# Deeper weight prefetch in the third branch-merge stage, with the first half of `w_out` loaded ahead of the output projection

A Trainium2 kernel in raw Bass, reviewed for correctness before it was run.

## The reference

~~~python
import jax, jax.numpy as jnp
from jax import lax
import numpy as np
D_MODEL = 1024
BATCH = 1
SEQ = 256
DEPTH = 2
CTX_LEN = 256
GRID_W = 64
HEAD_DIM = 64
BRANCH_WIDTH = 512
N_BRANCH = 3
CONV_WIDTH = BRANCH_WIDTH
CONV_K = 3
NA_HEADS = BRANCH_WIDTH // HEAD_DIM
NA_WIDTH = NA_HEADS * HEAD_DIM
NA_ROWS_MAX = 8
NA_COLS = 16
NA_QCOL_BLOCK = 16
NA_KCOL_BLOCK = 32
SW_Q_HEADS = BRANCH_WIDTH // HEAD_DIM
SW_KV_HEADS = 2
SW_Q_WIDTH = SW_Q_HEADS * HEAD_DIM
SW_KV_WIDTH = SW_KV_HEADS * HEAD_DIM
SW_WINDOW = 128
SW_BLOCK = 128
ROPE_BASE = 10000.0
ROPE_AXIS_FREQS = HEAD_DIM // 4
N_EXPERTS = 16
EXPERT_FF = 1024
CAPACITY_FACTOR = 2
RMS_EPS = 1e-6
NEG = -1e30
IN_SPLITS = [CONV_WIDTH] * 3 + [NA_WIDTH] * 3 + [SW_Q_WIDTH, SW_KV_WIDTH, SW_KV_WIDTH] + [D_MODEL] * N_BRANCH
IN_WIDTH = 3 * CONV_WIDTH + 3 * NA_WIDTH + SW_Q_WIDTH + 2 * SW_KV_WIDTH + N_BRANCH * D_MODEL
kernel_name = 'hybrid_dit_conv_natten_swa_ec_moe'
def rms_norm(x, g):
    xf = x.astype(jnp.float32)
    y = xf * lax.rsqrt(jnp.mean(xf * xf, axis=-1, keepdims=True) + RMS_EPS)
    return (y * g.astype(jnp.float32)).astype(x.dtype)
def modulate(h, shift, scale):
    return h * (1 + scale) + shift
def split_in(z):
    offs, acc = [], 0
    for s in IN_SPLITS[:-1]:
        acc += s
        offs.append(acc)
    return jnp.split(z, offs, axis=-1)
def heads(t, n):
    return t.reshape(t.shape[0], t.shape[1], n, HEAD_DIM)
def axial_rope(n_tokens):
    t = jnp.arange(n_tokens, dtype=jnp.int32)
    row = (t // GRID_W).astype(jnp.float32)
    col = (t % GRID_W).astype(jnp.float32)
    inv = ROPE_BASE ** (-jnp.arange(ROPE_AXIS_FREQS, dtype=jnp.float32) / ROPE_AXIS_FREQS)
    ang = jnp.concatenate([row[:, None] * inv, col[:, None] * inv], axis=-1)
    return jnp.cos(ang), jnp.sin(ang)
def apply_rope(x, cos, sin):
    xf = x.astype(jnp.float32)
    half = HEAD_DIM // 2
    x1, x2 = xf[..., :half], xf[..., half:]
    cs, sn = cos[None, :, None, :], sin[None, :, None, :]
    return jnp.concatenate([x1 * cs - x2 * sn, x1 * sn + x2 * cs], axis=-1).astype(x.dtype)
def short_conv(u, w):
    return lax.conv_general_dilated(u, w[:, None, :], window_strides=(1,),
                                    padding=((CONV_K // 2, CONV_K // 2),),
                                    dimension_numbers=('NWC', 'WIO', 'NWC'),
                                    feature_group_count=u.shape[-1])
def context_attention(q, k, v, sink):
    B, L, H, Dh = q.shape
    Hk = k.shape[2]
    G = H // Hk
    qg = q.reshape(B, L, Hk, G, Dh)
    s = jnp.einsum('bqkgd,blkd->bkgql', qg, k).astype(jnp.float32) * (Dh ** -0.5)
    if sink is not None:
        sk = jnp.broadcast_to(sink.astype(jnp.float32).reshape(Hk, G, 1, 1), (B, Hk, G, L, 1))
        s = jnp.concatenate([s, sk], axis=-1)
    p = jax.nn.softmax(s, axis=-1)[..., :L].astype(v.dtype)
    o = jnp.einsum('bkgql,blkd->bqkgd', p, v)
    return o.reshape(B, L, H * Dh)
def neighbourhood_attention(q, k, v, kc, vc, rpb):
    B, S, H, Dh = q.shape
    rows = S // GRID_W
    kr = min(NA_ROWS_MAX, rows)
    ncb = GRID_W // NA_QCOL_BLOCK
    scale = Dh ** -0.5
    qcols = np.arange(GRID_W).reshape(ncb, NA_QCOL_BLOCK)
    kstart = np.clip(np.arange(ncb) * NA_QCOL_BLOCK - NA_COLS // 2, 0, GRID_W - NA_KCOL_BLOCK)
    kcols = kstart[:, None] + np.arange(NA_KCOL_BLOCK)
    cstart = np.clip(qcols - NA_COLS // 2, 0, GRID_W - NA_COLS)
    col_ok = (kcols[:, None, :] >= cstart[..., None]) & (kcols[:, None, :] < cstart[..., None] + NA_COLS)
    dcol_idx = np.clip(kcols[:, None, :] - qcols[..., None] + NA_COLS - 1, 0, 2 * NA_COLS - 2)
    qg = q.reshape(B, rows, ncb, NA_QCOL_BLOCK, H, Dh)
    kg = k.reshape(B, rows, GRID_W, H, Dh)
    vg = v.reshape(B, rows, GRID_W, H, Dh)
    n_loc = kr * NA_KCOL_BLOCK
    def row_block(r):
        rs = jnp.clip(r - kr // 2, 0, rows - kr)
        kb = lax.dynamic_slice_in_dim(kg, rs, kr, axis=1)[:, :, kcols]
        vb = lax.dynamic_slice_in_dim(vg, rs, kr, axis=1)[:, :, kcols]
        qb = lax.dynamic_index_in_dim(qg, r, axis=1, keepdims=False)
        s_loc = jnp.einsum('bjqhd,brjkhd->bhjqrk', qb, kb).astype(jnp.float32) * scale
        dr_idx = rs + jnp.arange(kr) - r + NA_ROWS_MAX - 1
        bias = rpb[:, dr_idx[:, None, None, None], dcol_idx[None]]
        bias = bias.transpose(0, 2, 3, 1, 4).astype(jnp.float32)
        s_loc = jnp.where(col_ok[:, :, None, :], s_loc + bias[None], NEG)
        s_loc = s_loc.reshape(B, H, ncb, NA_QCOL_BLOCK, n_loc)
        s_ctx = jnp.einsum('bjqhd,blhd->bhjql', qb, kc).astype(jnp.float32) * scale
        p = jax.nn.softmax(jnp.concatenate([s_loc, s_ctx], axis=-1), axis=-1).astype(v.dtype)
        p_loc = p[..., :n_loc].reshape(B, H, ncb, NA_QCOL_BLOCK, kr, NA_KCOL_BLOCK)
        return (jnp.einsum('bhjqrk,brjkhd->bjqhd', p_loc, vb)
                + jnp.einsum('bhjql,blhd->bjqhd', p[..., n_loc:], vc))
    out = lax.map(row_block, jnp.arange(rows))
    return jnp.moveaxis(out, 0, 1).reshape(B, S, H * Dh)
def window_attention(q, k, v, kc, vc, sink):
    B, S, H, Dh = q.shape
    Hk = k.shape[2]
    G = H // Hk
    L = kc.shape[1]
    nb = S // SW_BLOCK
    span = SW_BLOCK + 2 * SW_WINDOW
    scale = Dh ** -0.5
    pad = ((0, 0), (SW_WINDOW, SW_WINDOW), (0, 0), (0, 0))
    kpad, vpad = jnp.pad(k, pad), jnp.pad(v, pad)
    qall = q.reshape(B, nb, SW_BLOCK, Hk, G, Dh)
    sk = jnp.broadcast_to(sink.astype(jnp.float32).reshape(Hk, G, 1, 1), (B, Hk, G, SW_BLOCK, 1))
    def block(n):
        start = n * SW_BLOCK
        kb = lax.dynamic_slice_in_dim(kpad, start, span, axis=1)
        vb = lax.dynamic_slice_in_dim(vpad, start, span, axis=1)
        qb = lax.dynamic_index_in_dim(qall, n, axis=1, keepdims=False)
        qpos = start + jnp.arange(SW_BLOCK)
        kpos = start - SW_WINDOW + jnp.arange(span)
        ok = (jnp.abs(qpos[:, None] - kpos[None, :]) <= SW_WINDOW) & (kpos[None, :] >= 0) & (kpos[None, :] < S)
        s_loc = jnp.einsum('bqkgd,blkd->bkgql', qb, kb).astype(jnp.float32) * scale
        s_loc = jnp.where(ok, s_loc, NEG)
        s_ctx = jnp.einsum('bqkgd,blkd->bkgql', qb, kc).astype(jnp.float32) * scale
        p = jax.nn.softmax(jnp.concatenate([s_loc, s_ctx, sk], axis=-1), axis=-1).astype(v.dtype)
        return (jnp.einsum('bkgql,blkd->bqkgd', p[..., :span], vb)
                + jnp.einsum('bkgql,blkd->bqkgd', p[..., span:span + L], vc))
    out = lax.map(block, jnp.arange(nb))
    return jnp.moveaxis(out, 0, 1).reshape(B, S, H * Dh)
def merge_branches(outs, gate_logits, w_branch, w_out):
    merged = jax.nn.sigmoid(gate_logits[0]) * (outs[0] @ w_branch[0])
    for i in range(1, N_BRANCH):
        merged = merged + jax.nn.sigmoid(gate_logits[i]) * (outs[i] @ w_branch[i])
    return merged @ w_out
def expert_choice_ffn(h, w_router, w_gate, w_up, w_down):
    B, N, D = h.shape
    cap = CAPACITY_FACTOR * N // N_EXPERTS
    aff = jax.nn.softmax((h @ w_router).astype(jnp.float32), axis=-1)
    gate, idx = lax.top_k(jnp.swapaxes(aff, 1, 2), cap)
    bidx = jnp.arange(B)[:, None, None]
    xe = h[bidx, idx]
    a = jnp.einsum('becd,edf->becf', xe, w_gate)
    u = jnp.einsum('becd,edf->becf', xe, w_up)
    ye = jnp.einsum('becf,efd->becd', jax.nn.silu(a) * u, w_down) * gate[..., None].astype(h.dtype)
    return jnp.zeros_like(h).at[bidx, idx].add(ye)
def setup_inputs(seed: int = 0) -> dict:
    key = jax.random.key(seed)
    ks = jax.random.split(key, 19)
    D = D_MODEL
    def nrm(k, shape, scale):
        return jax.random.normal(k, shape, jnp.float32) * scale
    return {
        'x': nrm(ks[0], (BATCH, SEQ, D), 1.0),
        'c': nrm(ks[1], (BATCH, D), 1.0),
        'ctx': nrm(ks[2], (BATCH, CTX_LEN, D), 1.0),
        'c_ctx': nrm(ks[3], (D,), 1.0),
        'w_ada': nrm(ks[4], (DEPTH, D, 6 * D), 0.5 * D ** -0.5),
        'b_ada': nrm(ks[5], (DEPTH, 6 * D), 0.02),
        'g_mix': 1.0 + nrm(ks[6], (DEPTH, D), 0.02),
        'w_in': nrm(ks[7], (DEPTH, D, IN_WIDTH), D ** -0.5),
        'conv_w': nrm(ks[8], (DEPTH, CONV_K, CONV_WIDTH), CONV_K ** -0.5),
        'na_rpb': nrm(ks[9], (DEPTH, NA_HEADS, 2 * NA_ROWS_MAX - 1, 2 * NA_COLS - 1), 0.1),
        'sw_sink': nrm(ks[10], (DEPTH, SW_Q_HEADS), 0.5),
        'w_branch': nrm(ks[11], (DEPTH, N_BRANCH, BRANCH_WIDTH, D), BRANCH_WIDTH ** -0.5),
        'w_out': nrm(ks[12], (DEPTH, D, D), D ** -0.5),
        'g_ffn': 1.0 + nrm(ks[13], (DEPTH, D), 0.02),
        'w_router': nrm(ks[14], (DEPTH, D, N_EXPERTS), D ** -0.5),
        'w_exp_gate': nrm(ks[15], (DEPTH, N_EXPERTS, D, EXPERT_FF), D ** -0.5),
        'w_exp_up': nrm(ks[16], (DEPTH, N_EXPERTS, D, EXPERT_FF), D ** -0.5),
        'w_exp_down': nrm(ks[17], (DEPTH, N_EXPERTS, EXPERT_FF, D), EXPERT_FF ** -0.5),
        'g_final': 1.0 + nrm(ks[18], (D,), 0.02),
    }
def reference(x, c, ctx, c_ctx, w_ada, b_ada, g_mix, w_in, conv_w, na_rpb, sw_sink, w_branch, w_out,
              g_ffn, w_router, w_exp_gate, w_exp_up, w_exp_down, g_final):
    S = x.shape[1]
    cos, sin = axial_rope(S)
    xc = ctx
    for l in range(DEPTH):
        last = l == DEPTH - 1
        mod = (jax.nn.silu(c) @ w_ada[l] + b_ada[l])[:, None, :]
        mod_c = (jax.nn.silu(c_ctx)[None] @ w_ada[l] + b_ada[l])[:, None, :]
        sh1, sc1, gt1, sh2, sc2, gt2 = jnp.split(mod, 6, axis=-1)
        csh1, csc1, cgt1, csh2, csc2, cgt2 = jnp.split(mod_c, 6, axis=-1)
        h = modulate(rms_norm(x, g_mix[l]), sh1, sc1)
        hc = modulate(rms_norm(xc, g_mix[l]), csh1, csc1)
        a_b, a_c, a_x, na_q, na_k, na_v, sw_q, sw_k, sw_v, ga, gb, gc = split_in(h @ w_in[l])
        ca_b, ca_c, ca_x, cna_q, cna_k, cna_v, csw_q, csw_k, csw_v, cga, cgb, cgc = split_in(hc @ w_in[l])
        kc_na, vc_na = heads(cna_k, NA_HEADS), heads(cna_v, NA_HEADS)
        kc_sw, vc_sw = heads(csw_k, SW_KV_HEADS), heads(csw_v, SW_KV_HEADS)
        o_a = a_b * short_conv(a_c * a_x, conv_w[l])
        o_b = neighbourhood_attention(heads(na_q, NA_HEADS), heads(na_k, NA_HEADS), heads(na_v, NA_HEADS),
                                      kc_na, vc_na, na_rpb[l])
        o_c = window_attention(apply_rope(heads(sw_q, SW_Q_HEADS), cos, sin),
                               apply_rope(heads(sw_k, SW_KV_HEADS), cos, sin),
                               heads(sw_v, SW_KV_HEADS), kc_sw, vc_sw, sw_sink[l])
        x = x + gt1 * merge_branches((o_a, o_b, o_c), (ga, gb, gc), w_branch[l], w_out[l])
        if not last:
            co_a = ca_b * short_conv(ca_c * ca_x, conv_w[l])
            co_b = context_attention(heads(cna_q, NA_HEADS), kc_na, vc_na, None)
            co_c = context_attention(heads(csw_q, SW_Q_HEADS), kc_sw, vc_sw, sw_sink[l])
            xc = xc + cgt1 * merge_branches((co_a, co_b, co_c), (cga, cgb, cgc), w_branch[l], w_out[l])
        x = x + gt2 * expert_choice_ffn(modulate(rms_norm(x, g_ffn[l]), sh2, sc2),
                                        w_router[l], w_exp_gate[l], w_exp_up[l], w_exp_down[l])
        if not last:
            xc = xc + cgt2 * expert_choice_ffn(modulate(rms_norm(xc, g_ffn[l]), csh2, csc2),
                                               w_router[l], w_exp_gate[l], w_exp_up[l], w_exp_down[l])
    return rms_norm(x, g_final)
_drawn_inputs = setup_inputs
def setup_inputs(seed=0):
    import zlib
    import numpy as np
    out = dict(_drawn_inputs(seed))
    spreads = {}
    factors = {'g_mix': 4.159, 'na_rpb': 45.019, 'sw_sink': 8.0, 'g_ffn': 5.275, 'g_final': 8.302}
    for name, (base, spread) in spreads.items():
        noise = np.random.default_rng([zlib.crc32(name.encode()), seed]).standard_normal(out[name].shape)
        drawn = base * np.exp(spread * noise) if base else spread * noise
        out[name] = __import__('jax').numpy.asarray(drawn.astype(out[name].dtype))
    for name, factor in factors.items():
        out[name] = (out[name] * factor).astype(out[name].dtype)
    return out
~~~

## The kernel before

This version passed the check below.

Parts that the change does not touch are left out, as marked.

~~~python
from contextlib import ExitStack
import numpy as np
import concourse.bass as bass
from concourse import mybir
D = 1024
SEQ = 256
CTX = 256
TOK = SEQ + CTX
DEPTH = 2
GRID_W = 64
HD = 64
BW = 512
NE = 16
FF = 1024
CAP = 2 * SEQ // NE
KD = D // 128
KB = BW // 128
NTT = TOK // 128
RPB_R, RPB_C = 15, 31
RPB_REP = 65
NEG = -1e30
EPS = 1e-6
SLOT = 4096
NRING = 8
SLAB = 56280
NWIN = 8
STREAM = [2, 3]
ORDER = [[2, 3, 6, 7, 4, 5, 8, 0, 1], [9, 4, 3, 6, 7, 5, 8, 0, 1, 2]]
NSL = [len(o) for o in ORDER]
NCH = 6 * NE
GATE_AT = [0] + [6 * e - 2 for e in range(1, NE)]
UP_AT = [c + 2 for c in GATE_AT]
DOWN_AT = [6 * e + 8 for e in range(NE - 1)] + [NCH - 2]
CHUNK = {c + h: (e, part, h) for part, first in enumerate((GATE_AT, UP_AT, DOWN_AT)) for e, c in enumerate(first) for h in range(2)}
NBLK = 3
COL = dict(ab=0, ac=512, ax=1024, nq=1536, nk=2048, nv=2560, sq=3072, sk=3584, sv=3712, gate=3840)
# ... lines 37 to 39 left out
def shape_constants():
# ... lines 41 to 63 left out
    slots = np.tile(np.arange(1, CAP + 1, dtype=np.float32), (128, 1))
    flat = [ident, rope.reshape(128, -1), rot, swmask.reshape(128, -1), namask, sel.reshape(128, -1), slots]
    return np.ascontiguousarray(np.concatenate(flat, axis=1))
CONST_W = [128, 512, 128, 512, 256, 256, CAP]
class Step:
    def __init__(self, ac_tile=None, act=None, arrive=None, arrived=None, at=None, b=None, bank=None, before=None, bias=None,
                 bias_before=None, blk=None, br=None, c_tile=None, chunk=None, code=None, col=None, d=None, d_tile=None,
                 dve=None, end=None, expert=None, first=None, gate=None, grp=None, gt_free=None, half=None, hh=None, hts=None,
                 i=None, info=None, k=None, kind=None, kk=None, l=None, layer=None, lg=None, lt=None, lts=None, early=None, turned=None, mods=None, n=None, normalised=None,
                 nk=None, ns=None, ntt=None, o_ready=None, o_ready_need=None, ord=None, out=None, out_tile=None, p=None,
# ... lines 74 to 100 left out
        self.gt_free = gt_free
        self.half = half
        self.hh = hh
        self.hts = hts
# ... lines 105 to 154 left out
class Plan:
# ... lines 156 to 176 left out
    def add(self, kind, **kw):
        s = Step(kind=kind, layer=self.layer, **kw)
        self.steps[self.layer].append(s)
        return s
    def tile(self, act=False, dve=False, bank=None):
# ... lines 182 to 196 left out
        return t
    def load(self, parts, place=None, free=None):
        size = sum(shape[0] * shape[1] for _, shape, _ in parts)
        if place is None:
# ... lines 201 to 209 left out
        if len(self.chunks) >= NWIN:
            before.append(self.chunks[-NWIN])
        self.occupants = [o for o in self.occupants if not (lo <= o[0] and o[1] <= hi)]
        c = Step(n=i, at=lo, arrived=self.arrive[i], before=before, parts=parts, split_end=None, used_tile=None)
        self.occupants.append((lo, hi, c))
        self.chunks.append(c)
        self.add("load", chunk=c)
        return c
    def block(self, chunk, at, width, col, kk, n, src, out, tile, **kw):
        b = Step(b=len(self.blocks), chunk=chunk, at=at, width=width, col=col, kk=kk, n=n, src=src, tile=tile, out=out, **kw)
        self.blocks.append(b)
        chunk.split_end = b.b + 1
        return b
# ... lines 223 to 228 left out
WAHEAD = 2
NWS = WAHEAD + 1
def make_plan():
    P = Plan()
    def finish_block(b):
# ... lines 234 to 237 left out
        if b.out == "v":
            def turn_back():
                b.out_tile = P.tile(dve=True)
                P.add("finish", blk=b)
            P.deferred.append(turn_back)
        elif b.out in ("sk", "sq"):
            def rope():
                b.rot_tile = P.tile(dve=True)
# ... lines 246 to 248 left out
                P.add("finish", blk=b)
            P.deferred.append(rope)
    def emit(atom):
        kind = atom[0]
# ... lines 253 to 263 left out
    def ada(l, c, loaded=None):
        def go():
            halves = loaded or [P.load([(0, (4, 512), ("w_ada", l, 512 * c, 512, 4 * r, 4))]) for r in range(2)]
            v, half = c // 2, c % 2
            mm = P.tile(dve=True)
            for ch in halves:
                ch.used_tile = mm.ready
            s = P.add("ada", l=l, v=v, half=half, chunk=halves, tile=mm)
            def turn():
                s.out = [P.tile(dve=True) for _ in range(2 if v == SC2 else 1)]
                if v != GT2V:
                    P.mods += len(s.out)
                P.add("ada2", l=l, v=v, half=half, out=s.out, tile=mm)
            P.deferred.append(turn)
        return go
    def window_load(l, c):
        return l, c, [P.load([(0, (4, 512), ("w_ada", l, 512 * c, 512, 4 * r, 4))]) for r in range(2)]
    def window_ada(l, c, pieces):
        mm = P.tile(act=True)
        for ch in pieces:
            ch.used_tile = mm.ready
        P.turns += 1
        s = Step(kind="wada", layer=P.layer, l=l, v=c // 2, half=c % 2, chunk=pieces, tile=mm, turned=P.turns)
        if s.v != GT2V:
            P.mods += 1
        return s
    for l in range(DEPTH):
        P.layer = l
        last = l == DEPTH - 1
        NT = SEQ if last else TOK
        P.first_tile = P.tiles
        if l == 0:
            P.add("pre", tile=P.tile(act=True))
# ... lines 297 to 304 left out
        def expert_load(*free, early=early, l=l):
            P.add("expert_load", d=len(early), ns=l, early=free)
            early.append(free)
        turns = [Step(kind="trmod", layer=l, which=0, k=k, ntt=4, tile=P.tile(act=True), mods=P.mods, hts=8 * l + k) for k in range(KD)]
        def col_chunk(name, l=l):
            return [P.load([(0, (8, 256), ("w_in", l, COL[name] + 256 * r, 256))]) for r in range(2)]
        ac_tiles = []
        for name in ("ac", "ax", "ab"):
            ch = col_chunk(name)
            for i in range(KB):
                t = P.tile(act=name == "ac", dve=name != "ac", bank=7 - i if turns else None)
                b = P.block(ch[i // 2], 0, 256, 128 * (i % 2), 8, NT, "h", name, t, i=i)
                if name == "ac":
                    ac_tiles[i:] = [t]
# ... lines 319 to 337 left out
        def qk(br, p, l=l, NT=NT):
            info = Step(br=br, p=p)
            atoms = []
            if br == "na":
                ch = P.load([(0, (8, 128), ("w_in", l, COL["nq"] + 128 * p, 128)),
                             (1024, (8, 128), ("w_in", l, COL["nk"] + 128 * p, 128))])
                for j, (name, n) in enumerate((("nq", NT), ("nk", TOK))):
                    t = None
                    b = P.block(ch, 1024 * j, 128, 0, 8, n, "h", name, None, p=p, info=info)
                    atoms += [("call", (lambda b=b: open_tile(b, dict(act=True, dve=True))))] + ksteps(P, b)
                    def fin(b=b):
                        finish_block(b)
                        info.ready = ("dve_evicted", b.tile.dve)
                    atoms.append(("call", fin))
            else:
                names = (("sk", TOK),) if p == 0 else ()
                names += (("sq", NT),)
                parts = []
                for j, (name, n) in enumerate(names):
                    c = COL["sk"] if name == "sk" else COL["sq"] + 128 * p
                    parts.append((1024 * j, (8, 128), ("w_in", l, c, 128)))
                ch = P.load(parts)
                for j, (name, n) in enumerate(names):
                    b = P.block(ch, 1024 * j, 128, 0, 8, n, "h", name, None, p=p, info=info)
                    atoms += [("call", (lambda b=b: open_tile(b, dict(act=True))))] + ksteps(P, b)
                    atoms.append(("done", b))
            return info, atoms
        def open_tile(b, kw):
            b.tile = P.tile(**kw)
        ch = col_chunk("nv")
        sv = None
        for i in range(KB + 1):
            if i == KB:
                ch = P.load([(0, (8, 128), ("w_in", l, COL["sv"], 128))])
            b = P.block(ch[i // 2] if i < KB else ch, 0, 256 if i < KB else 128, 128 * (i % 2) if i < KB else 0, 8, TOK, "h", "v", P.tile(act=True), i=i)
            run(ksteps(P, b) + [("done", b)])
# ... lines 374 to 376 left out
            sv = b
        def dload(i, d2, at_=(None, None), l=l):
            return (P.load([(0, (8, 256), ("w_in", l, COL["gate"] + D * i + 256 * d2, 256))], at_[0]),
                    P.load([(0, (4, 256), ("w_branch", l * 3 + i, 256 * d2, 256))], at_[1]))
        def dpair(i, d2, loaded, l=l, NT=NT):
            gch, rch = loaded
            atoms = []
            for j in range(2):
                d = 2 * d2 + j
                g = P.block(gch, 0, 256, 128 * j, 8, NT, "h", "gate", None, i=i, d=d)
                atoms += [("call", (lambda b=g: open_tile(b, dict(act=True))))] + ksteps(P, g)
                r = P.block(rch, 0, 256, 128 * j, 4, NT, "o%d" % i, "br", None, i=i, d=d, gate=g)
                def fin_g(b=g):
                    b.gt_free = P.gt_free
                    finish_block(b)
                atoms.append(("call", fin_g))
                atoms += [("call", (lambda b=r: open_tile(b, dict(dve=True))))] + ksteps(P, r)
                def fin_r(b=r):
# ... lines 395 to 400 left out
                    finish_block(b)
                atoms.append(("call", fin_r))
            return atoms
        def attention(br, p, info, fill):
            units = []
            for grp in range(1 if last else 2):
# ... lines 407 to 412 left out
                for hh in range(2):
                    for j in range(2):
                        units.append(Step(br=br, p=p, hh=hh, qt=2 * grp + j, u=P.units + len(units), info=info,
                                          nk=TOK if grp == 0 else CTX, set=st, end=hh == 1 and j == 1, bias=None, layer=l))
                st.end = P.units + len(units)
# ... lines 418 to 430 left out
                n = 0
                while fill and n < per:
                    a = fill.pop(0)
                    emit(a)
                    n += a[0] == "k"
                while fill and fill[0][0] != "k":
                    emit(fill.pop(0))
            for x in units:
                normalise()
                P.add("score", unit=x)
                piece()
                turn()
                P.scored = x
            run(fill)
        def normalise():
            if P.scored:
                P.add("normalise", unit=P.scored)
            if P.lower:
                P.add("o_low", set=P.lower.set)
                P.lower = None
        def turn():
            if P.turned:
                P.add("pv", set=P.turned.set)
                P.lower, P.turned = P.turned, None
            if P.scored:
                P.add("turn", unit=P.scored)
                if P.scored.end:
                    P.turned = P.scored
                P.scored = None
        P.o_need = {0: o_conv}
        info = first_info
        for p in range(KB):
            if p + 1 < KB:
                nxt, atoms = qk("na", p + 1)
            else:
                nxt, atoms = qk("sw", 0)
            sums = dpair(0, p, dload(0, p))
            if p == KB - 1:
                a, b = len(atoms) // 2, KD + 2 + KB + 2
                sums = atoms[:a] + sums[:b] + atoms[a:] + sums[b:]
                atoms = []
            attention("na", p, info, atoms + sums)
            info = nxt
        o_na = P.obs
        na_done = Step(o_ready=("pv_ready", P.sets))
        modulated = []
        def ada_at(c, place, free, l=l):
            halves = [P.load([(0, (4, 512), ("w_ada", l, 512 * c, 512, 4 * r, 4))], place[r], None if modulated else free) for r in range(2)]
            modulated[:] = halves
            return ada(l, c, halves)
        ahead = qk("sw", 1), dload(1, 0)
        for p in range(KB):
            (nxt, atoms), loaded = ahead
            ahead = (qk("sw", p + 2) if p + 2 < KB else (None, [])), dload(1 if p + 1 < KB else 2, (p + 1) % KB)
            sums = dpair(1, p, loaded)
            if last:
                mid = len(sums) // 2
                def modulate(c):
                    return "call", lambda: ada_at(c, (4 * SLOT, 5 * SLOT), na_done)()
                first, second = ((None, 4), (5, 6), (7, 8), (9, None))[p]
                sums = sums[:mid] + [modulate(c) for c in (first,) if c] + sums[mid:] + [modulate(c) for c in (second,) if c]
            attention("sw", p, info, atoms + sums)
            info = nxt
        o_sw = P.obs
        branch_done = Step(used_tile=P.tiles)
        loaded = ahead[1]
        normalise()
        extra = [] if last else [4, 5, 6, 7, 8, 9, 10, 11]
        def modulate():
            if extra:
                ada_at(extra.pop(0), (3 * SLOT, 3 * SLOT + 2048), branch_done)()
        for d2 in range(4):
            atoms = dpair(2, d2, loaded)
            if d2 < 3:
                loaded = dload(2, d2 + 1)
            mid = len(atoms) // 2
            if d2 == 0:
                run(atoms[:1 + KD // 2])
                turn()
                P.scored = None
                run(atoms[1 + KD // 2:1 + KD])
                turn()
                normalise()
                run(atoms[1 + KD:mid])
            else:
                run(atoms[:mid])
            modulate()
            run(atoms[mid:])
            if d2 == 0:
                P.add("gt2_bias", l=l, sets=P.sets)
                if last:
                    expert_load(Step(o_ready=("pv_ready", P.sets)), *modulated)
            modulate()
        P.c_tile = P.tiles
        stage_c_end = P.tiles
        for b in [x for x in P.blocks if x.src[0] == "o" and x.o_ready_need is None]:
            b.o_ready_need = {"o0": o_conv, "o1": o_na, "o2": o_sw}[b.src]
        ns = 1 if last else 2
        ch = [P.load([(0, (8, 512), ("w_out", l, 512 * half, 512))]) for half in range(2)]
        dense_done = Step(used_tile=stage_c_end)
        late = []
        P.add("router_load", c_tile=stage_c_end)
        if last:
            for _ in range(3):
                expert_load(dense_done)
            late = [window_load(l, c) for c in (10, 11)]
            soon = {}
        else:
            soon = {}
            for d, c in ((3, 0), (5, 1)):
                at_ = SLOT * ORDER[l][2 + c]
                soon[d] = ada(l + 1, c, [P.load([(0, (4, 512), ("w_ada", l + 1, 512 * c, 512, 4 * r, 4))], at_ + 2048 * r, dense_done) for r in range(2)])
                soon[d, "c"] = P.chunks[-2:]
            for _ in range(2):
                expert_load(dense_done)
        def turn_x(b):
            P.add("xt", d=b.d, ns=ns, blk=b, tile=P.tile(act=True))
        for d in range(8):
            out_tile = P.tile(dve=True) if d else None
            b = P.block(ch[d // 4], 0, 512, 128 * (d % 4), 8, NT, "m", "out", P.tile(act=True), d=d, ord=8 * l + d)
            steps = ksteps(P, b)
            run(steps[:4])
            if d:
                prior.out_tile = out_tile
                P.add("finish", blk=prior)
            run(steps[4:])
            if d == 0:
                P.add("router_weights", mods=P.mods)
            b.mods = P.mods
            run([("done", b)])
            if d:
                turn_x(prior)
            if d == 4:
                P.add("logits", d=0, ns=ns)
            if d == 5:
                P.add("presquare", d=0, ntt=2 * ns, x_updated=halved)
            if d == 6:
                P.add("presquare", d=1, ntt=2 * ns, x_updated=prior.out_tile.dve)
            if d == 4:
                halved = prior.out_tile.dve
            if d in soon:
                soon[d]()
                expert_load(*soon[d, "c"])
                late.append(window_load(l + 1, len(late) + 2))
            prior = b
        bias_tile = P.tile(dve=True)
        P.add("router_bias", tile=bias_tile)
        prior.out_tile = P.tile(dve=True)
        P.add("finish", blk=prior)
        dense_end = P.tiles
        turn_x(prior)
        P.add("logits", d=1, ns=ns)
        lt, at = P.tile(dve=True), P.tile(dve=True, bank=3)
        late = [window_ada(*a) for a in late]
        P.add("route", ns=ns, l=l, early=late, lt=lt, at=at, code=P.tile(dve=True))
        for c in range(len(early), NSL[l]):
            j = ORDER[l][c]
            if j < STREAM[l]:
                expert_load(*[o for a, b, o in P.occupants if a < SLOT * (j + 1) and SLOT * j < b and o.expert is None])
            else:
                expert_load(Step(used_tile=dense_end))
        m = P.add("moe", ns=ns, tiles=P.tiles,
                  c_tile=stage_c_end, d_tile=dense_end, recent=list(P.recent), act=P.act, dve=P.dve)
        P.occupants = [(SLOT * j, SLOT * (j + 1), Step(expert=l, slot=ORDER[l].index(j))) for j in range(NRING)]
# ... lines 595 to 602 left out
    for l in range(DEPTH):
        out, layer_blocks = [], [s.blk for s in P.steps[l] if s.kind == "k" and s.k == 0]
        ahead = {a.b: c for a, c in zip(layer_blocks[1:], layer_blocks[WAHEAD + 1:])}
        for s in P.steps[l]:
            second = s.kind == "k" and s.blk is layer_blocks[1]
            if s.kind == "k" and s.k == 0 and s.blk.b in ahead and not second:
                out.append(Step(kind="split", layer=l, blk=ahead[s.blk.b]))
            if s.kind == "trmod" and s.k == 0:
                out += [Step(kind="split", layer=l, blk=b) for b in layer_blocks[:2]]
            out.append(s)
            if s.kind == "trmod" and s.k == KD - 1:
                out.append(Step(kind="split", layer=l, blk=layer_blocks[2]))
            if s.kind == "done" and s.blk is layer_blocks[0]:
                out.append(Step(kind="split", layer=l, blk=ahead[layer_blocks[1].b]))
        P.steps[l] = out
    return P
def hybrid_dit_kernel(nc, A, out):
    f32 = mybir.dt.float32
    f32r = mybir.dt.float32r
    ALU = mybir.AluOpType
    ACT = mybir.ActivationFunctionType
    AX = mybir.AxisListType
    P = make_plan()
    ctx = ExitStack()
    with ctx:
        slab = ctx.enter_context(nc.sbuf_tensor("slab", [128, SLAB], f32))
# ... lines 629 to 638 left out
        R_X = region(16384)
        R_RING = region(NRING * 16384)
        R_HT = R_RING + 6 * 16384
        R_WS = region(8192 * NWS)
        R_MRG = region(16384)
        R_PT = region(12288)
        R_P = region(4096)
        R_BIAS = region(2048)
        R_GT = region(2048)
        R_QT = region(2048)
        R_VSW = region(2048)
        X = sb("X", [128, NTT, D], R_X)
# ... lines 651 to 653 left out
        R_O = R_RING + 2 * 16384
        R_Q = R_RING + 4 * 16384
        OH, OL = [], []
        for l, (n, o_at) in enumerate(((TOK, R_O), (SEQ, R_O + 16384))):
            OH.append([sb(f"OH{l}{i}", [128, KB, n], o_at + 32 * n * i, f32r) for i in range(2)])
            OL.append([sb(f"OL{l}{i}", [128, KB, n], o_at + 32 * n * i + 16 * n, f32r) for i in range(2)])
        V = sb("V", [128, NTT, BW], R_Q)
        VS = sb("VS", [128, NTT, 128], R_VSW)
        dup = [sb(f"dup{i}", [128, 2, 2, TOK], R_Q + 8192 + 8192 * i, f32r) for i in range(2)]
        stk = [sb(f"stk{i}", [128, 2, TOK], R_Q + 24576 + 4096 * i, f32r) for i in range(2)]
        AC = sb("AC", [128, KB, TOK], R_Q + 8192)
        U = sb("U", [128, KB, 2, SEQ + 2], R_Q + 16384)
        MH = [sb(f"MH{l}", [128, KD, n], at_, f32r) for l, (n, at_) in enumerate(((TOK, R_Q), (SEQ, R_Q + 16384)))]
        ML = [sb(f"ML{l}", [128, KD, n], at_, f32r) for l, (n, at_) in enumerate(((TOK, R_Q + 16384), (SEQ, R_Q + 24576)))]
        RPBT = [sb(f"RPBT{l}", [8 * RPB_R, RPB_REP, RPB_C], R_O + 16384 + 8192 * l) for l in range(DEPTH)]
        tiled = [nc.dram_tensor(f"rpb_tiled{l}", (8 * RPB_R, RPB_REP * RPB_C), f32, kind="Internal").ap() for l in range(DEPTH)]
        HH = sb("HH", [128, KD, TOK], R_HT, f32r)
        HL = sb("HL", [128, KD, TOK], R_HT + 16384, f32r)
        WH = [sb(f"WH{i}", [128, KD, 128], R_WS + 8192 * i, f32r) for i in range(NWS)]
        WL = [sb(f"WL{i}", [128, KD, 128], R_WS + 8192 * i + 4096, f32r) for i in range(NWS)]
        MRG = [sb(f"MRG{l}", [128, KD, n], R_MRG) for l, n in enumerate((TOK, SEQ))]
        PTL = sb("PTL", [128, 2, 4, SEQ], R_PT)
        PTC = sb("PTC", [128, 2, 2, SEQ], R_PT + 8192)
        PB = [sb(f"PB{i}", [128, TOK], R_P + 2048 * i) for i in range(2)]
        FT = [sb(f"FT{i}", [128, TOK], R_P + 2048 * i) for i in range(2)]
        YT = [sb(f"YT{i}", [128, TOK], R_P + 2048 * i) for i in range(2)]
        CT = sb("CT", [128, 2, SEQ], R_P)
        BIAS = [sb(f"BIAS{i}", [128, SEQ], (R_BIAS if i < 2 else R_PT + 8192) + 1024 * i) for i in range(4)]
        GT = sb("GT", [128, TOK], R_GT)
        QT = sb("QT", [128, TOK], R_QT)
        VT = [sb(f"VT{i}", [128, TOK], at_) for i, at_ in enumerate((R_GT, R_QT))]
        MB = sb("MB", [128, TOK], R_PT + 8192)
        XN = sb("XN", [128, NTT, D], R_MRG)
        XT = [sb(f"XT{l}", [128, KD, n], R_MRG) for l, n in enumerate((TOK, SEQ))]
        WS2 = sb("WS2", [128, KD, 2, NE], R_QT)
        SHW = sb("SHW", [128, KD, 2, NE], R_QT + 1024)
        SQA = sb("SQA", [128, 512], R_BIAS)
        SQD = sb("SQD", [128, NTT, 128], R_GT)
        XG = [sb(f"XG{i}", [128, 512], R_WS + 20480 + 2048 * i) for i in range(2)]
        MBW = [sb(f"MBW{i}", [128, 512], R_PT + 4096 + 2048 * i) for i in range(2)]
        LG = sb("LG", [128, TOK], R_WS + 16384)
        WK = sb("WK", [32, SEQ], R_WS + 18432)
        MASK = sb("MASK", [32, SEQ], R_WS + 19456)
        CUM = sb("CUM", [32, SEQ], R_WS + 20480)
        CODE = sb("CODE", [32, SEQ], R_WS + 21504)
        LGT = sb("LGT", [128, NTT, NE], R_GT)
        CODT = sb("CODT", [128, 2, 2, NE], R_PT + 5120)
        SELP = [sb(f"SELP{i}", [128, 2, 2, 2, CAP], R_WS + 16384 + 1024 * i) for i in range(2)]
        SELG = sb("SELG", [128, 2, 128], R_PT + 4096)
        GT2 = sb("GT2", [128, 512], R_PT + 10240)
        TH = sb("TH", [128, 512], R_PT)
        HID = sb("HID", [128, 512], R_PT + 8192)
        XEP = [[sb(f"XEP{n}{i}", [128, 2, KD * n, CAP], at_) for i, at_ in enumerate((R_P, R_QT))] for n in (1, 2)]
        HIDT = [sb(f"HIDT{i}", [128, KD, 64], at_) for i, at_ in enumerate((R_BIAS, R_PT + 2048))]
        STB = [sb(f"STB{i}", [128, SEQ], R_GT + 1024 * i) for i in range(2)]
        YE = sb("YE", [128, 512], R_WS + 18432)
        GF = sb("GF", [128, D], R_RING)
        CONST = sb("CONST", [128, sum(CONST_W)], region(4 * sum(CONST_W)))
        at = [sum(CONST_W[:i]) for i in range(len(CONST_W) + 1)]
        IDENT = CONST[:, at[0]:at[1]]
        ROPE = CONST[:, at[1]:at[2]].rearrange("p (a t) -> p a t", a=2)
        ROT = CONST[:, at[2]:at[3]]
        SWM = CONST[:, at[3]:at[4]].rearrange("p (a t) -> p a t", a=2)
        NAM = CONST[:, at[4]:at[5]]
        SELB = CONST[:, at[5]:at[6]].rearrange("p (a t) -> p a t", a=2)
        SLOTS = CONST[:, at[6]:at[7]]
        NROW1, NROW2, NROW3 = 128, 16 + DEPTH * 12, 12
        C_COND, C_CONV, C_FFN = NROW1, NROW1 + 16, NROW1 + NROW2
        NCOLS = NROW1 + NROW2 + 4 * NROW3
        COLS = sb("COLS", [128, NCOLS], region(4 * NCOLS))
        ROWS = sb("ROWS", [128, 2, 128], R_P)
        ROWS3 = sb("ROWS3", [NROW3, 512], R_P + 1024)
        RPB = sb("RPB", [8 * RPB_R, DEPTH, RPB_C], R_QT)
        CS = sb("CS", [128, KD, 32], region(1024))
        MOD = sb("MOD", [128, DEPTH, 6, KD, 2], region(4 * DEPTH * 96))
        WR = sb("WR", [128, DEPTH, KD, NE], region(4 * DEPTH * KD * NE))
        SINK = sb("SINK", [128, DEPTH, 8], region(4 * DEPTH * 8))
        AFF = sb("AFF", [128, 2, 2, NE], region(256))
        SM = sb("SM", [128, 176], region(704))
        SS, VV, SD, RS, NW = (SM[:, 4 * i:4 * i + 4] for i in range(5))
        RMX, RSUM = SM[:, 20:24], SM[:, 24:28]
        M8 = SM[0:32, 28:36]
        MX = [SM[:, 36 + 2 * i:38 + 2 * i] for i in range(2)]
        NM = [SM[:, 40 + i:41 + i] for i in range(2)]
        ES = [SM[:, 44 + 3 * i:47 + 3 * i] for i in range(2)]
        RSM = [SM[:, 50 + i:51 + i] for i in range(2)]
        RED = SM[:, 52:60].rearrange("p (k s) -> p k s", k=4)
        TC = SM[:, 60:76]
        T2 = SM[:, 76:92]
        PRIME = SM[:, 92:112]
        LRED = [SM[:, 60 + 8 * i:68 + 8 * i].rearrange("p (k s) -> p k s", k=4) for i in range(3)]
        SSP = SM[:, 112:128].rearrange("p (t i) -> p t i", i=4)
        BR = SM[:, 128:160].rearrange("p (q e) -> p q e", q=2)
        SCN = SM[:, 160:176].rearrange("p (k q) -> p k q", q=2)
        REDN = SM[:, 84:92].rearrange("p (k s) -> p k s", k=4)
        WRN = sb("WRN", [128, KD, NE], R_VSW)
        SUMJ = sb("SUMJ", [128, 32], R_VSW + 512)
        BANK = [ctx.enter_context(nc.psum_tensor(f"bank{i}", [128, 512], f32)) for i in range(8)]
        BLK, SB_, TB, PVB = BANK, BANK[3:5], BANK[5:7], BANK[7]
        GAB, UAB, XGB, HTB, YAB, SCB = BANK[0], BANK[1], BANK[2:4], BANK[4], BANK[5], BANK[6:8]
        LGB, LATE = BANK[7], BANK[4:7]
        def sem(name):
            return ctx.enter_context(nc.semaphore(name))
# ... lines 757 to 834 left out
        NS = [2] * (DEPTH - 1) + [1]
        ADDS = [4 * n for n in NS]
# ... lines 837 to 848 left out
        NPAIR = NE // 2
# ... lines 850 to 881 left out
        NCONST = 10
        block = ctx.enter_context(nc.Block())
        @block.sync
        def _(sp):
# ... lines 886 to 907 left out
            for l in range(DEPTH + 1):
                for s in P.steps[l]:
                    if s.kind == "load":
                        c = s.chunk
                        wait_released(sp, c.before)
# ... lines 913 to 922 left out
                    elif s.kind == "gt2_bias":
                        sp.wait_ge(pv_ready, s.sets)
                        G = 2 * (s.l + 1)
# ... lines 926 to 948 left out
        def _(pool):
# ... lines 950 to 966 left out
            for l in range(DEPTH):
                for s in P.steps[l]:
                    if s.kind == "bias":
# ... lines 970 to 976 left out
                        for rr in range(2):
# ... lines 978 to 981 left out
                            pool.dma_start(BIAS[x.at][64 * rr:64 * rr + 64, :].rearrange("p (r k) -> p r k", r=4),
                                           toeplitz).then_inc(bias_in[x.bias % 2], 16)
                        turned_to.append(x)
                        if l < DEPTH - 1:
                            mask(turned_to.pop(0))
# ... lines 987 to 1015 left out
        def _(act):
# ... lines 1017 to 1046 left out
            for l in range(DEPTH + 1):
                for s in P.steps[l]:
# ... lines 1049 to 1089 left out
                    elif kind == "done":
# ... lines 1091 to 1100 left out
                        elif b.out == "nq":
                            for hh in range(2):
                                for half in range(2):
                                    last = nc.scalar.activation(dup[b.p % 2][64 * half:64 * half + 64, 0, hh, 0:b.n],
                                                                t[64 * hh:64 * hh + 64, 0:b.n], ACT.Copy, scale=HD ** -0.5)
                            last.then_inc(act_evicted, 1)
# ... lines 1107 to 1125 left out
                    elif kind == "finish" and s.blk.rope:
# ... lines 1127 to 1131 left out
                        else:
                            for hh in range(2):
                                for half in range(2):
                                    last = nc.scalar.copy(dup[0][64 * half:64 * half + 64, 0, hh, 0:b.n], QT[64 * hh:64 * hh + 64, 0:b.n])
                        last.then_inc(qk_hi, 1)
                    elif kind == "score":
# ... lines 1138 to 1185 left out
                    elif kind == "moe":
                        G = 2 if s.ns == 2 else 4
# ... lines 1188 to 1211 left out
        def _(dve):
# ... lines 1213 to 1233 left out
            def finish_modulation(s, turned, sums, reduced, natural=False):
                reduced(nc.vector.tensor_reduce(sums, turned, AX.X, ALU.add))
                m = MOD[:, s.l, s.v, 4 * s.half:4 * s.half + 4, :]
                c0, g0 = 48 * s.l + 8 * s.v + 4 * s.half, 96 + 8 * s.l + 4 * s.half
                bias, gain = COLS[:, c0:c0 + 4], COLS[:, g0:g0 + 4]
                ffn = COLS[:, C_FFN:NCOLS].rearrange("p (k r) -> p r k", r=NROW3)
                if natural:
                    m, gain = SCN[:, 4 * s.half:4 * s.half + 4, :], COLS[:, g0 + 16:g0 + 20]
                elif s.v in (SH2, SC2):
                    bias, gain = ffn[:, 4 * s.l + 2 * (s.v - SH2) + s.half, :], ffn[:, 8 + 2 * s.l + s.half, :]
                bias, gain = (v.unsqueeze(2).broadcast_to((128, 4, 2)) for v in (bias, gain))
                add = nc.vector.tensor_tensor(m, sums, bias, ALU.add)
# ... lines 1246 to 1256 left out
            for l in range(DEPTH + 1):
                for s in P.steps[l]:
# ... lines 1259 to 1274 left out
                    elif kind == "ada2":
                        if s.v == GT2V:
                            dve.wait_ge(gt2_in, 32)
                            dve.wait_ge(blk_ready, s.out[0].ready)
                            g2 = GT2[64 * s.half:64 * s.half + 64, :]
                            nc.vector.tensor_tensor(g2, BLK[s.out[0].bank][64 * s.half:64 * s.half + 64, :], g2, ALU.add).then_inc(dve_evicted, 1)
                        else:
                            for i, t in enumerate(s.out):
# ... lines 1283 to 1297 left out
                    elif kind == "done":
# ... lines 1299 to 1326 left out
                        elif b.out == "nq":
                            dve.wait_ge(act_evicted, b.tile.act)
                            for hh in range(2):
                                own = slice(64 * hh, 64 * hh + 64)
                                for half in range(2):
                                    last = nc.vector.scalar_tensor_tensor(dup[b.p % 2][64 * half:64 * half + 64, 1, hh, 0:b.n], t[own, 0:b.n], HD ** -0.5,
                                                                          dup[b.p % 2][own, 0, hh, 0:b.n].bitcast(f32), ALU.mult, ALU.subtract)
                            last.then_inc(dve_evicted, 1)
# ... lines 1335 to 1354 left out
                    elif kind == "finish":
# ... lines 1356 to 1361 left out
                        elif b.out in ("sk", "sq"):
# ... lines 1363 to 1368 left out
                            for hh in range(2):
# ... lines 1370 to 1373 left out
                                else:
                                    for half in range(2):
                                        last = nc.vector.tensor_tensor(dup[0][64 * half:64 * half + 64, 1, hh, 0:b.n], QT[own, 0:b.n],
                                                                       dup[0][own, 0, hh, 0:b.n].bitcast(f32), ALU.subtract)
                            last.then_inc(qk_ready, 1)
# ... lines 1379 to 1438 left out
                    elif kind == "route":
# ... lines 1440 to 1461 left out
                        R = NE * ns
# ... lines 1463 to 1480 left out
                        for i, a in enumerate(s.early):
                            dve.wait_ge(late_turned, a.turned)
                            if a.v == GT2V:
                                if i == 0:
                                    dve.wait_ge(gt2_in, 32 + 64)
                                for c in range(2):
                                    rows = slice(64 * a.half + 32 * c, 64 * a.half + 32 * c + 32)
                                    nc.vector.tensor_tensor(GT2[rows, 0:256], LATE[i][rows, 256 * c:256 * c + 256], GT2[rows, 0:256], ALU.add)
                            else:
                                finish_modulation(a, by_column(LATE[i]), LRED[i], link)
                    elif kind == "moe":
                        G = 2 if s.ns == 2 else 4
# ... lines 1493 to 1562 left out
        def _(pe):
# ... lines 1564 to 1569 left out
            def modulation(s, halves=(0, 1)):
                t = open_tile(s.tile) if 0 in halves else BLK[s.tile.bank]
                for ch in s.chunk:
                    pe.wait_ge(w_in[ch.n], ch.arrived)
                w = [place(ch.at, (4, 512)) for ch in s.chunk]
                for kk in halves:
                    for j in range(4):
# ... lines 1577 to 1581 left out
            for l in range(DEPTH):
                first_block = True
                for s in P.steps[l]:
# ... lines 1585 to 1712 left out
                    elif kind == "route":
                        R = NE * s.ns
# ... lines 1715 to 1745 left out
                    elif kind == "moe":
                        G = 2 if s.ns == 2 else 4
# ... lines 1748 to 1863 left out
_INS = ["x", "c", "ctx", "c_ctx", "w_ada", "b_ada", "g_mix", "w_in", "conv_w", "na_rpb", "sw_sink", "w_branch", "w_out",
        "g_ffn", "w_router", "w_exp_gate", "w_exp_up", "w_exp_down", "g_final"]
def kernel(**inputs):
# ... lines 1867 to 1872 left out
    for name in _INS:
        a = _np.ascontiguousarray(inputs[name])
        arrays[f"in_{name}"] = a
        aps[name] = nc.dram_tensor(f"in_{name}", a.shape, _mybir.dt.from_np(a.dtype), kind="ExternalInput").ap()
    consts = shape_constants()
    arrays["consts"] = consts
    aps["consts"] = nc.dram_tensor("consts", consts.shape, _mybir.dt.float32, kind="ExternalInput").ap()
    out = nc.dram_tensor("out_0", (1, SEQ, D), _mybir.dt.float32, kind="ExternalOutput").ap()
# ... lines 1881 to 1884 left out
~~~

## The change

The change makes the weight stream of the last gated branch (`dpair(2, d2, ...)`) run two column pairs ahead instead of one. `dload(2, 1)` is issued right after the window attention, and each trip then loads pair `d2 + 2`. The first half of `w_out` is requested once pair 2 has been planned, so the output projection finds its weights already in SBUF. The aim is to hide DMA latency at the two stage boundaries without new buffers or semaphores.

~~~diff
--- before.py
+++ after.py
@@ -492,18 +492,18 @@
             attention("sw", p, info, atoms + sums)
             info = nxt
         o_sw = P.obs
         branch_done = Step(used_tile=P.tiles)
-        loaded = ahead[1]
+        loaded = [ahead[1], dload(2, 1)]
         normalise()
         extra = [] if last else [4, 5, 6, 7, 8, 9, 10, 11]
         def modulate():
             if extra:
                 ada_at(extra.pop(0), (3 * SLOT, 3 * SLOT + 2048), branch_done)()
         for d2 in range(4):
-            atoms = dpair(2, d2, loaded)
-            if d2 < 3:
-                loaded = dload(2, d2 + 1)
+            atoms = dpair(2, d2, loaded[d2])
+            if d2 < 2:
+                loaded.append(dload(2, d2 + 2))
             mid = len(atoms) // 2
             if d2 == 0:
                 run(atoms[:1 + KD // 2])
                 turn()
@@ -519,15 +519,17 @@
             if d2 == 0:
                 P.add("gt2_bias", l=l, sets=P.sets)
                 if last:
                     expert_load(Step(o_ready=("pv_ready", P.sets)), *modulated)
+            if d2 == 2:
+                ch = [P.load([(0, (8, 512), ("w_out", l, 0, 512))])]
             modulate()
         P.c_tile = P.tiles
         stage_c_end = P.tiles
         for b in [x for x in P.blocks if x.src[0] == "o" and x.o_ready_need is None]:
             b.o_ready_need = {"o0": o_conv, "o1": o_na, "o2": o_sw}[b.src]
         ns = 1 if last else 2
-        ch = [P.load([(0, (8, 512), ("w_out", l, 512 * half, 512))]) for half in range(2)]
+        ch.append(P.load([(0, (8, 512), ("w_out", l, 512, 512))]))
         dense_done = Step(used_tile=stage_c_end)
         late = []
         P.add("router_load", c_tile=stage_c_end)
         if last:
~~~

## The check

The check is the build for the chip, then a run in the instruction-level simulator with its race detector on. The run must end, and the outputs must be finite and agree with the reference within bounds. The ways it can end:

A. it passes
B. a data race: two accesses to the same memory (SBUF, PSUM or DRAM) that nothing orders, a PSUM bank conflict among them
C. a semaphore race: a wait that different increments can meet, or an increment or clear that is not ordered with a wait and can change what the wait sees
D. deadlock or hang: instructions wait on each other for ever, whether the build finds the cycle, the simulator stops, or the run times out
E. NaN or inf turns up in an output or on the way
F. wrong values: finite, but they differ from the reference by more than the check allows
G. a read of memory that was never written or still holds another tile's data, or an access out of bounds
H. the build refuses the kernel: no space, an operand or instruction that the hardware rules do not allow, or a check of the builder such as low-precision accumulation
I. the chip stops the program with an error

## The review, before the run

**What orders a load.** Every `P.load` becomes one step on the SP queue, issued in plan order after `wait_released(sp, c.before)`. `before` holds the displaced occupants. It also holds the chunk that last used the same window semaphore: `if len(self.chunks) >= NWIN: before.append(self.chunks[-NWIN])`, with `NWIN = 8`. A weight chunk counts as released when its last block has been split (`chunk.split_end = b.b + 1`). That field is set on the chunk object, so it is final by the time SP code is emitted. A modulation chunk is released by `ch.used_tile = mm.ready`.

**Ring space, layer 0 (2 slots, 8192 words).** The placement lines are not shown, so a cursor that wraps when a chunk does not fit is assumed. A pair takes 2048 + 1024 words. Three pairs exceed the ring by 1024 words plus any wrap waste, so pair `d2 + 2` can displace pair `d2` and chunks before it, but not pair `d2 + 1`. Tracing the cursor from 0 at `ac` puts pair (2,3) at 1024..4096 and `w_out` half 0 at 4096..8192. Half 0 then displaces only chunks already split, and half 1 goes to 0..4096. Space looks safe.

**Window semaphores, layer 0.** Here `extra` has eight entries, so each `modulate()` adds two loads to the same window sequence. The new order, numbered from pair 0:
- 0 g0, 1 b0, 2 g1, 3 b1 (before the loop)
- 4 g2, 5 b2, 6–7 ada 4, 8–9 ada 5 (`d2 == 0`)
- 10 g3, 11 b3, 12–13 ada 6, and so on (`d2 == 1`)

Each load needs the chunk eight places earlier:
- 8 and 9 need g0 and b0, which are split early in `d2 == 0`. Safe.
- 10 and 11 need g1 and b1. Their last blocks, for d=3, are split before the first k-steps of the d=2 gate and branch blocks. Those come before the middle `modulate()`. Safe.
- 12, the first half of ada 6, needs chunk 4, which is g2. That chunk feeds the gate blocks for d=4 and d=5, which run only in `d2 == 2`.

**The cycle.**
- The ada 6 step sits in the middle of `d2 == 1`. TensorE stops there in `pe.wait_ge(w_in[ch.n], ch.arrived)`.
- SP cannot issue that load until the d=5 gate block has been split.
- That split is emitted before the first k-step of the d=4 gate block, later in the plan. It writes a `WH`/`WL` slot of a ring of `NWS = 3`, last used three blocks earlier by the d=3 branch block.
- The d=3 branch block runs in the second half of `d2 == 1`, behind ada 6 on TensorE.

So TensorE waits for SP, SP waits for the split, and the split waits for TensorE. No other queue can break this. It is the unsatisfiable set of waits that the Trainium skill, "Debugging Trainium Hangs", lists first among kernel-level causes.

**Why the old order worked.** It ran g0, b0, g1, b1, ada 4, ada 5, g2, b2, ada 6. Ada 6 was index 10 and needed index 2, g1, whose last split falls in the first half of `d2 == 1`. One more pair in flight shifts the window by two chunks and uses up that margin.

**Other places.**
- Layer 1 has `extra = []` and three stream slots, so this interleaving does not arise there.
- `loaded[d2]` indices 0..3 are all filled before use. `ch` is created at `d2 == 2` and appended once, so `ch[d // 4]` still has two entries with the right columns.
- Shapes, dtypes, PSUM tiles and arithmetic are unchanged. A displaced chunk is still waited for, so no overwrite is expected before the stall.

Least trust: the `NWIN` reuse wait for the ada 6 loads in layer 0, behind the earlier `dload(2, 2)`.

Chances: A 4%, B 1%, C 1%, D 91%, E 0.5%, F 1%, G 1%, H 0.3%, I 0.2%.
Forecast: D.

## The result

The version deadlocked.

~~~text
DeadlockException: Deadlock detected!
simulate(): machine quiescent with 10 timeline(s) still parked — deadlock:
  core 0 I-1260: parked on SemWait { wait: SyncWait { sync_type: semaphore, id: 112, ant_name: Some("mod_ready"), wait_mode: sem_ge_imm, wait_value: Some(12), wait_reg: None }, receive_overhead_ns: 8 }
  core 0 I-2229: parked on SemWait { wait: SyncWait { sync_type: semaphore, id: 105, ant_name: Some("blk_ready"), wait_mode: sem_ge_imm, wait_value: Some(101), wait_reg: None }, receive_overhead_ns: 4 }
  core 0 I-369: parked on SemWait { wait: SyncWait { sync_type: semaphore, id: 109, ant_name: Some("split_lo"), wait_mode: sem_ge_imm, wait_value: Some(73), wait_reg: None }, receive_overhead_ns: 0 }
  core 0 I-4650: parked on SemWait { wait: SyncWait { sync_type: semaphore, id: 105, ant_name: Some("blk_ready"), wait_mode: sem_ge_imm, wait_value: Some(100), wait_reg: None }, receive_overhead_ns: 7 }
  core 0 I-4652: parked on DeviceAcquire { device: Engine { engine: DVE, component: WAIT_STAGE }, role: OTHER, parts: DeviceParts { mask: 65535, mode: 0 } }
  core 0 I-4654: parked on DeviceAcquire { device: Engine { engine: DVE, component: WAIT_STAGE }, role: OTHER, parts: DeviceParts { mask: 65535, mode: 0 } }
  core 0 I-4656: parked on DeviceAcquire { device: Engine { engine: DVE, component: WAIT_STAGE }, role: OTHER, parts: DeviceParts { mask: 65535, mode: 0 } }
  core 0 I-4658: parked on DeviceAcquire { device: Engine { engine: DVE, component: WAIT_STAGE }, role: OTHER, parts: DeviceParts { mask: 65535, mode: 0 } }
  core 0 I-4660: parked on DeviceAcquire { device: Engine { engine: DVE, component: WAIT_STAGE }, role: OTHER, parts: DeviceParts { mask: 65535, mode: 0 } }
  core 0 I-9373: parked on SemWait { wait: SyncWait { sync_type: semaphore, id: 179, ant_name: Some("w_in5"), wait_mode: sem_ge_imm, wait_value: Some(128), wait_reg: None }, receive_overhead_ns: 12 }
  Core 0: DVE waits for PE, PE waits for SP, SP waits for DVE.
  Core 0: DVE is stuck at I-4650 (TensorCopy, kernel.py:1276): blk_ready (Sem105) is 99 and must be >= 100. PE I-9381 (Matmult, kernel.py:1579) would add 1, but comes 8 instructions after I-9373, where PE is stuck; 197 more instructions would add to it.
  Core 0: PE is stuck at I-9373 (EventSemaphore, just before kernel.py:1579): w_in5 (Sem179) is 112 and must be >= 128. SP I-369 (DMACopy, kernel.py:916) would add 16, but SP is stuck at it; 11 more instructions would add to it.
[cut]
~~~

## The repair

A later version passed the same check. Against the failing version:

~~~diff
--- before.py
+++ after.py
@@ -17,19 +17,19 @@
 KB = BW // 128
 NTT = TOK // 128
 RPB_R, RPB_C = 15, 31
 RPB_REP = 65
 NEG = -1e30
 EPS = 1e-6
 SLOT = 4096
 NRING = 8
 SLAB = 56280
-NWIN = 8
+NWIN = 12
 STREAM = [2, 3]
 ORDER = [[2, 3, 6, 7, 4, 5, 8, 0, 1], [9, 4, 3, 6, 7, 5, 8, 0, 1, 2]]
 NSL = [len(o) for o in ORDER]
 NCH = 6 * NE
 GATE_AT = [0] + [6 * e - 2 for e in range(1, NE)]
 UP_AT = [c + 2 for c in GATE_AT]
 DOWN_AT = [6 * e + 8 for e in range(NE - 1)] + [NCH - 2]
 CHUNK = {c + h: (e, part, h) for part, first in enumerate((GATE_AT, UP_AT, DOWN_AT)) for e, c in enumerate(first) for h in range(2)}
 NBLK = 3
~~~

## Why

**The fault.** The prefetch keeps one more pair in flight, but the window of load semaphores stays at `NWIN = 8`. `P.load` makes each load after the first eight wait for the chunk eight places earlier: `before.append(self.chunks[-NWIN])`.

Number the layer 0 loads from the gate chunk of pair 0:
- 0–1 pair 0, 2–3 pair 1, 4–5 pair 2
- 6–7 ada 4, 8–9 ada 5
- 10–11 pair 3, 12–13 ada 6

Load 12, the first half of ada 6, must therefore wait for load 4, the gate chunk of pair 2. That chunk is released at `chunk.split_end = b.b + 1` of its last block, the d=5 gate block.

**The numbers match.** Counting blocks before `dpair(2, 0)` gives 12 conv, 7 for the first `qk` and the v blocks, 24 in the `na` loop and 19 in the `sw` loop. That makes 62, if the omitted lines add only `qk("na", 0)`. The d=5 gate block is then 72, and the SP's wait is `split_lo` at 73.

If the omitted lines also load eight one-part chunks, pair 2's gate chunk is chunk 45 and ada 6's first half is chunk 53. Both fall on window 5. The arrivals there are seven chunks, one of them in two parts, so 8 × 16 = 128. This is the `w_in5` value that PE lacks.

**Code order and cycle.**
- PE: the wait I-9373 comes before the eight matmuls of `modulation`, the last being I-9381. It runs between blocks 67 and 68.
- DVE: I-4650 comes before the split of block 72, which is emitted ahead of the first k-step of block 70. At ada 6 only the splits up to block 69 lie behind it, so `split_lo` can be at most 70.
- SP: I-369 is the load itself, held at `split_lo` 73.

PE waits for SP's load. SP waits for DVE's split. DVE waits for `blk_ready` 100, which I-9381 would add. The line of I-4650 is not printed. It lies just before the `ada2` branch, which fits the copy of the modulation result out of PSUM.

**The version before.** There ada 6 was loads 10 and 11, which need pair 1's chunks (`split_end` 69 and 70). The count at that point was exactly 70, so no margin existed to give away.

**The repair.** `NWIN = 12` is the only line changed, and it cures the cycle. Load 12 now needs load 0 (`split_end` 65) and load 13 needs load 1 (66). Both are split before ada 6.

The later loads also fit:
- ada 8 needs pair 2's chunks at 73 and 74, when 74 splits are behind it.
- ada 10 needs pair 3's gate chunk at 77, when 78 are.

The reuse rule itself is kept, so nothing is merely silenced. The fit at ada 8 is exact, so a further change of the load order calls for a new count.

**No part in it.** The early `w_out` load, `ch.append` and the list form of `loaded` stay in the version that passes. The early `dload` calls also stay; they shift the window but are sound with twelve semaphores.

**Not settled.** The engines behind I-1260 and I-2229 are not named in the shown text. They need no part in the cycle.

## On a chip

It would hang on a chip too: the three waits are real semaphore waits in in-order instruction streams, and each depends on work behind another of them. This rests on the kernel's code and on the Trainium skill, "Debugging Trainium Hangs", which names an unsatisfiable set of semaphore waits as a cause of kernel hangs; no chip run is shown.

## The review in hindsight

The review was right in letter and place. The deciding step was numbering the loads in plan order and applying `self.chunks[-NWIN]`: "12, the first half of ada 6, needs chunk 4, which is g2". It then located the split of the d=5 gate block behind ada 6.

Two details can be sharpened. The review closed the cycle with the reuse of a `WH`/`WL` slot last used by the d=3 branch block. The run shows DVE parked earlier, on `blk_ready` 100, which the modulation's last matmul would give. DVE therefore never reaches that split. The step itself shows this in code: the modulation tile is made with `P.tile(dve=True)`, so DVE must read it in its own program order.

The review also spoke of a margin that the new pair "uses up", naming only g1 for the old order. The second half of ada 6 needed b1 as well, at `split_end` 70, which is exactly the number of splits emitted by then. The old margin was zero.

## What to carry to other kernels

When a prefetch is deepened, recount every load's reuse distance over the whole interleaved load order, not only the buffer space. For a load that must wait for a chunk from N places back, check that nothing needed for that chunk's release waits, on any engine, behind the step that consumes the new load. Widening the semaphore window with the prefetch depth removed the cycle here; check the remaining margins by count, since some may be exact.
